# A change to a kernel

A Trainium2 kernel in Tile. Each change is traced through the code before it is run; then its result is given, and at the end why.

## The inputs

From the reference program:

~~~python
D_MODEL = 1024
BATCH = 1
SEQ = 512
DEPTH = 1
GRID_W = 64
CTX_LEN = 256
N_ADA = 6
HG_HEADS = 8
HG_DK = 128
HG_DV = 128
HG_CHUNK = 64
CONV_CH = 1024
CONV_K = 31
ATT_HEADS = 8
ATT_KV_HEADS = 4
ATT_GROUP = ATT_HEADS // ATT_KV_HEADS
HEAD_DIM = 128
ROPE_THETA = 10000.0
Q_BLOCK = 128
PEER_HEADS = 8
PEER_NKEYS = 128
PEER_EXPERTS = PEER_NKEYS * PEER_NKEYS
PEER_DQ = 256
PEER_TOPK = 16
PEER_BLOCK = 128
N_BRANCH = 3
EPS = 1e-6
ALPHA = (2 * DEPTH) ** 0.25
BETA = (8 * DEPTH) ** -0.25
IN_SPLITS = (
    ('hg_q', HG_HEADS * HG_DK),
    ('hg_f_fwd', HG_HEADS * HG_DK),
    ('hg_f_bwd', HG_HEADS * HG_DK),
    ('hg_i', HG_HEADS * HG_DV),
    ('hg_g', HG_HEADS * HG_DV),
    ('conv_glu', 2 * CONV_CH),
    ('att_q', ATT_HEADS * HEAD_DIM),
    ('att_k', ATT_KV_HEADS * HEAD_DIM),
    ('att_v', ATT_KV_HEADS * HEAD_DIM),
    ('merge_gate', N_BRANCH * D_MODEL),
)
IN_WIDTH = sum(w for _, w in IN_SPLITS)
_first_inputs = setup_inputs
~~~

The reference program's inputs, by name, type and shape:

~~~text
x: float32 [1, 512, 1024]
c: float32 [1, 1024]
ctx: float32 [1, 256, 1024]
c_ctx: float32 [1024]
w_ada: float32 [1, 1024, 6144]
b_ada: float32 [1, 6144]
w_in: float32 [1, 1024, 12288]
hg_lb_logits: float32 [1, 2, 1024]
hg_norm_g: float32 [1, 128]
w_hg_o: float32 [1, 1024, 1024]
conv_dw: float32 [1, 31, 1024]
conv_b: float32 [1, 1024]
conv_ln_g: float32 [1, 1024]
conv_ln_b: float32 [1, 1024]
w_conv_o: float32 [1, 1024, 1024]
att_qn_g: float32 [1, 128]
att_kn_g: float32 [1, 128]
w_att_o: float32 [1, 1024, 1024]
w_out: float32 [1, 1024, 1024]
ln1_g: float32 [1, 1024]
ln1_b: float32 [1, 1024]
peer_wq: float32 [1, 1024, 2048]
peer_k1: float32 [1, 128, 128]
peer_k2: float32 [1, 128, 128]
peer_u: float32 [1, 16384, 1024]
peer_v: float32 [1, 16384, 1024]
ln2_g: float32 [1, 1024]
ln2_b: float32 [1, 1024]
~~~

## The kernel

This version passes the check below.

~~~python
from contextlib import ExitStack
import numpy as np
import concourse.bass as bass
import concourse.tile as tile
from concourse import mybir
from concourse.masks import make_identity
F32 = mybir.dt.float32
F32R = mybir.dt.float32r
I32 = mybir.dt.int32
U32 = mybir.dt.uint32
U8 = mybir.dt.uint8
BF16 = mybir.dt.bfloat16
F16 = mybir.dt.float16
GS = 2.0 ** 15
AF = mybir.ActivationFunctionType
ALU = mybir.AluOpType
AX = mybir.AxisListType
PSUM = bass.MemoryType.PSUM
T, TC, D, KT = 512, 256, 1024, 8
NB, NBC = T // 128, TC // 128
H = 8
NCAND = 50
TOPK = 16
EPS = 1e-6
ALPHA = 2 ** 0.25
TINY = float(np.finfo(np.float32).tiny)
LEVELS = (1, 2, 4, 8, 16, 32, 64)
Z_Q, Z_FF, Z_FB, Z_I, Z_G, Z_CA, Z_CG, Z_AQ, Z_AK, Z_AV, Z_MG = 0, 8, 16, 24, 32, 40, 48, 56, 64, 68, 72
def host_layout(inp):
    f = np.float32
    a = {k: np.asarray(v) for k, v in inp.items()}
    def cols(w, n):
        w = w.reshape(KT, 128, w.shape[-1] // n, n)
        return np.ascontiguousarray(w.transpose(2, 1, 0, 3))
    def part(v):
        return np.ascontiguousarray(v.reshape(-1, 128).T)
    o = {}
    o['xT'] = np.ascontiguousarray(a['x'][0].T.reshape(KT, 128, T).transpose(1, 0, 2))
    o['cT'] = np.ascontiguousarray(a['ctx'][0].T.reshape(KT, 128, TC).transpose(1, 0, 2))
    o['x'] = np.ascontiguousarray(a['x'][0].reshape(NB, 128, D))
    o['cc'] = np.ascontiguousarray(np.stack([a['c'][0].reshape(KT, 128).T, a['c_ctx'].reshape(KT, 128).T], -1))
    o['w_ada'] = cols(a['w_ada'][0], 512)
    o['b_ada'] = part(a['b_ada'][0])
    o['b_row'] = np.ascontiguousarray(a['b_ada'])
    o['w_in'] = cols(a['w_in'][0], 128)
    o['lbl'] = np.ascontiguousarray(a['hg_lb_logits'][0].reshape(2, H, 128).transpose(2, 0, 1))
    o['hg_g'] = np.ascontiguousarray(a['hg_norm_g'].T)
    for n in ('w_hg_o', 'w_conv_o', 'w_att_o', 'w_out'):
        o[n] = cols(a[n][0], 128)
    o['dw'] = np.ascontiguousarray(a['conv_dw'][0].T.reshape(KT, 128, 31).transpose(1, 0, 2))
    o['cb'] = part(a['conv_b'][0])
    o['clg'] = part(a['conv_ln_g'][0])
    o['clb'] = part(a['conv_ln_b'][0])
    for n in ('att_qn_g', 'att_kn_g', 'ln1_g', 'ln1_b', 'ln2_g', 'ln2_b'):
        o[n] = np.ascontiguousarray(a[n])
    o['wq'] = cols(a['peer_wq'][0], 128)
    pu, pv = a['peer_u'][0].reshape(128, 128, KT, 128), a['peer_v'][0].reshape(128, 128, D)
    o['uT'] = np.ascontiguousarray(pu.transpose(1, 3, 2, 0)).reshape(128, 128, D)
    o['u'] = np.ascontiguousarray(a['peer_u'][0])
    o['v'] = np.ascontiguousarray(a['peer_v'][0])
    o['iota'] = np.broadcast_to(np.arange(128, dtype=f), (128, 128)).copy()
    o['k12T'] = np.ascontiguousarray(np.stack([a['peer_k1'][0].T, a['peer_k2'][0].T], 1))
    t = np.arange(T)
    row, col = (t // 64).astype(f), (t % 64).astype(f)
    inv = (10000.0 ** (-np.arange(32, dtype=f) / 32)).astype(f)
    ang = np.concatenate([row[:, None] * inv, col[:, None] * inv], -1).astype(f)
    cos = np.repeat(np.cos(ang), 2, -1).astype(f)
    sin = np.repeat(np.sin(ang), 2, -1).astype(f)
    sin[:, 0::2] *= -1
    o['cosT'] = np.ascontiguousarray(cos.T)
    o['sinT'] = np.ascontiguousarray(sin.T)
    d = np.arange(128)
    o['swap'] = (d[:, None] == (d ^ 1)[None]).astype(f)
    o['iotac'] = np.broadcast_to(np.repeat(np.arange(NCAND, dtype=f), TOPK), (128, NCAND * TOPK)).copy()
    s = np.arange(128)
    m = [((s[:, None] // (2 * h) == s[None] // (2 * h)) & (s[:, None] // h != s[None] // h)) for h in LEVELS]
    o['masks'] = np.ascontiguousarray(np.stack(m, 1).astype(f))
    return o
def body(tc, I, O):
    nc = tc.nc
    V, A, P, G = nc.vector, nc.scalar, nc.tensor, nc.gpsimd
    def dbg(name, src):
        if name in O:
            nc.sync.dma_start(O[name], src)
    def ap3(t, off, *dims):
        a = t[:]
        return bass.AP(tensor=a.tensor, offset=a.offset + off, ap=[list(a.ap[0])] + [list(d) for d in dims])
    def rowbc(src, n):
        return bass.AP(tensor=src.tensor, offset=src.offset, ap=[[0, 128], [1, n]])
    es = ExitStack()
    const = es.enter_context(tc.tile_pool(name="const", bufs=1))
    wes = ExitStack()
    wp = es.enter_context(tc.tile_pool(name="w", bufs=8))
    pmm = wes.enter_context(tc.tile_pool(name="pmm", bufs=3, space=PSUM))
    ident = const.tile([128, 128], F32, name="ident")
    make_identity(nc, ident)
    ones = const.tile([128, 1], F32, name="ones")
    V.memset(ones, 1.0)
    mhalf = const.tile([128, 8], F32, name="mhalf")
    V.memset(mhalf, -0.5)
    def wload(src, subs=(V, V)):
        raw = wp.tile([128, KT, 128], F32, name="wraw", bufs=3)
        nc.sync.dma_start(raw, src)
        his, los = [], []
        for i in range(2):
            r = raw[:, 4 * i:4 * i + 4, :]
            hi = wp.tile([128, 4, 128], F32R, name="whi")
            A.activation(hi, r, AF.Copy)
            lo = wp.tile([128, 4, 128], F32R, name="wlo")
            subs[i].tensor_sub(lo, r, hi.bitcast(F32))
            his.append(hi)
            los.append(lo)
        return his, los
    def split(hi, lo, src):
        A.activation(hi, src, AF.Copy)
        V.tensor_sub(lo, src, hi.bitcast(F32))
    def mm3(out, l, r, first, last):
        (lh, ll), (rh, rl) = l, r
        P.matmul(out, ll, rh, start=first, stop=False)
        P.matmul(out, lh, rl, start=False, stop=False)
        P.matmul(out, lh, rh, start=False, stop=last)
    def projT(out, w, x):
        for k in range(KT):
            mm3(out, [a[k // 4][:, k % 4, :] for a in w], [a[:, k, :] for a in x], k == 0, k == KT - 1)
    def pspow(out, ps, mul, tmp):
        V.tensor_scalar(tmp, ps, mul, EPS, op0=ALU.mult, op1=ALU.add)
        G.tensor_tensor(out, tmp, mhalf[:, :tmp.shape[-1]], op=ALU.pow)
    mod = const.tile([128, 48, 2], F32, name="mod")
    silc = const.tile([128, KT, 2], F32, name="silc")
    bada = const.tile([128, 48], F32, name="bada")
    cc = const.tile([128, KT, 2], F32, name="cc")
    nc.scalar.dma_start(cc, I['cc'])
    nc.scalar.dma_start(bada, I['b_ada'])
    A.activation(silc, cc, AF.Sigmoid)
    V.tensor_mul(silc, silc, cc)
    def ada(t, pool, names=("araw",), row="arow"):
        ps = pmm.tile([128, 512], F32, name="mm")
        for q_ in range(4):
            raw = pool.tile([128, 2, 512], F32, name=names[q_ % len(names)])
            nc.sync.dma_start(raw, I['w_ada'][t, :, q_ * 2:q_ * 2 + 2, :])
            for k in range(2):
                P.matmul(ps[:2, :], silc[:, q_ * 2 + k, :], raw[:, k, :], start=q_ + k == 0, stop=q_ * 2 + k == 7)
        row = pool.tile([128, 512], F32, name=row)
        V.tensor_copy(row[:2, :], ps[:2, :])
        pt = pmm.tile([128, 4, 2], F32, name="mm")
        for i in range(4):
            P.matmul(pt[:, i, :], row[:2, i * 128:(i + 1) * 128], ident[:2, :2], start=True, stop=True)
        V.tensor_tensor(mod[:, 4 * t:4 * t + 4, :], pt, bada[:, 4 * t:4 * t + 4, None].to_broadcast([128, 4, 2]), op=ALU.add)
    css = ExitStack()
    cst = css.enter_context(tc.tile_pool(name="cst", bufs=1))
    masks = cst.tile([128, 7, 128], U8, name="masks")
    hgn = cst.tile([128, 1], F32, name="hgn")
    nc.scalar.dma_start(hgn, I['hg_g'])
    dw = cst.tile([128, KT, 31], F32, name="dw")
    nc.scalar.dma_start(dw, I['dw'])
    chan = {}
    for n in ('cb', 'clg', 'clb'):
        chan[n] = cst.tile([128, KT], F32, name=n)
        nc.scalar.dma_start(chan[n], I[n])
    es1 = ExitStack()
    es2 = ExitStack()
    xp = es2.enter_context(tc.tile_pool(name="xp", bufs=1))
    xhl = [xp.tile([128, KT, T], F32R, name=n) for n in ("xh", "xl")]
    cxs = ExitStack()
    cx = cxs.enter_context(tc.tile_pool(name="cx", bufs=1))
    chl = [cx.tile([128, KT, TC], F32R, name=n) for n in ("ch", "cl")]
    hcs = ExitStack()
    hc = hcs.enter_context(tc.tile_pool(name="hc", bufs=1))
    og = hc.tile([128, H, T], F32, name="og")
    u = hc.tile([128, KT, T], F32, name="u")
    hs = ExitStack()
    hp = hs.enter_context(tc.tile_pool(name="hp", bufs=2))
    psc = hs.enter_context(tc.tile_pool(name="psc", bufs=2, space=PSUM))
    pms = hs.enter_context(tc.tile_pool(name="pms", bufs=3, space=PSUM))
    for t in range(4):
        ada(t, hp, ("F", "KS", "QP"), "sg")
    V.tensor_scalar(mod[:, 8:16, :], mod[:, 8:16, :], 1.0, None, op0=ALU.add)
    for src, hl, j, n in (('xT', xhl, 0, T), ('cT', chl, 1, TC)):
        for k in range(KT):
            raw = hp.tile([128, T], F32, name="sg")
            nc.scalar.dma_start(raw[:, :n], I[src][:, k, :])
            xm = hp.tile([128, T], F32, name="KM")
            V.tensor_scalar(xm[:, :n], raw[:, :n], mod[:, 8 + k, j:j + 1], mod[:, k, j:j + 1], op0=ALU.mult, op1=ALU.add)
            split(hl[0][:, k, :], hl[1][:, k, :], xm[:, :n])
    mf = hp.tile([128, 7, 128], F32, name="F")
    nc.scalar.dma_start(mf, I['masks'])
    V.tensor_copy(masks, mf)
    lbl = cst.tile([128, 2, H], F32, name="lbl")
    nc.scalar.dma_start(lbl, I['lbl'])
    lbe = cst.tile([128, 2, H], F32, name="lbe")
    V.tensor_sub(lbe, lbl, lbl)
    A.activation(lbe, lbe, AF.Exp)
    lbp = cst.tile([128, 2, H], F32, name="lbp")
    V.reciprocal(lbp, lbe)
    V.tensor_mul(lbp, lbp, lbe)
    lb = cst.tile([128, 2, H], F32, name="lb")
    V.tensor_sub(lb, lbp, lbp)
    omlb = cst.tile([128, 2, H], F32, name="omlb")
    V.tensor_scalar(omlb, lb, -1.0, 1.0, op0=ALU.mult, op1=ALU.add)
    def gates(ps, h, d, f, k, n):
        s = hp.tile([128, T], F32, name="sg")
        A.activation(s[:, :n], ps, AF.Sigmoid)
        V.tensor_scalar(f, s[:, :n], omlb[:, d, h:h + 1], lb[:, d, h:h + 1], op0=ALU.mult, op1=ALU.add)
        V.tensor_scalar(f, f, TINY, None, op0=ALU.max)
        s = hp.tile([128, T], F32, name="sg")
        A.activation(s[:, :n], ps, AF.Sigmoid, scale=-1.0)
        V.tensor_scalar(k, s[:, :n], omlb[:, d, h:h + 1], None, op0=ALU.mult)
    def head(h, Vx, Vc):
        wq, wf, wb, wg = [wload(I['w_in'][z + h]) for z in (Z_Q, Z_FF, Z_FB, Z_G)]
        F = hp.tile([128, 2, T], F32, name="F")
        KS = hp.tile([128, 2, T], F32, name="KS")
        QP = hp.tile([128, 2, T], F32, name="QP")
        KT_ = hp.tile([128, 6, 128], F32, name="KTt")
        S = hp.tile([128, 2, NB, 128], F32, name="S")
        for d, w in ((0, wf), (1, wb)):
            ps = pmm.tile([128, T], F32, name="mm")
            projT(ps[:, :TC], w, chl)
            fc = hp.tile([128, TC], F32, name="fc")
            kc = hp.tile([128, TC], F32, name="kc")
            gates(ps[:, :TC], h, d, fc, kc, TC)
            sc = hp.tile([128, TC + 1], F32, name="scan")
            if d == 0:
                V.memset(sc[:, TC:TC + 1], 1.0)
                V.tensor_tensor_scan(ap3(sc, TC - 1, [-1, TC]), ap3(fc, TC - 1, [-1, TC]), ap3(fc, TC - 1, [-1, TC]),
                                     initial=1.0, op0=ALU.mult, op1=ALU.bypass)
                V.tensor_mul(kc, kc, sc[:, 1:])
            else:
                V.memset(sc[:, 0:1], 1.0)
                V.tensor_tensor_scan(sc[:, 1:], fc, fc, initial=1.0, op0=ALU.mult, op1=ALU.bypass)
                V.tensor_mul(kc, kc, sc[:, :TC])
            pt = pms.tile([128, NBC, 128], F32, name="ms")
            for b in range(NBC):
                P.transpose(pt[:, b, :], kc[:, b * 128:(b + 1) * 128], ident)
            kt = hp.tile([128, NBC, 128], F32, name="kct")
            A.activation(kt, pt, AF.Copy)
            ps = pms.tile([128, 128], F32, name="ms")
            for b in range(NBC):
                P.matmul(ps, kt[:, b, :], Vc[:, b, :], start=b == 0, stop=b == NBC - 1)
            V.tensor_copy(S[:, d, 0 if d == 0 else NB - 1, :], ps)
        for d, w in ((0, wf), (1, wb)):
            ps = pmm.tile([128, T], F32, name="mm")
            projT(ps, w, xhl)
            gates(ps, h, d, F[:, d, :], KS[:, d, :], T)
        ps = pmm.tile([128, T], F32, name="mm")
        projT(ps, wq, xhl)
        s = hp.tile([128, T], F32, name="sg")
        A.activation(s, ps, AF.Sigmoid)
        q = hp.tile([128, T], F32, name="q", bufs=1)
        V.tensor_mul(q, ps, s)
        for d in range(2):
            V.tensor_mul(QP[:, d, :], q, F[:, d, :])
        scT = hp.tile([128, NB, 128], F32, name="scT")
        KM = hp.tile([128, T], F32, name="KM")
        V.tensor_add(KM, KS[:, 0, :], KS[:, 1, :])
        ps = psc.tile([128, NB, 128], F32, name="sc")
        for b in range(NB):
            P.matmul(ps[:, b, :], KM[:, b * 128:(b + 1) * 128], q[:, b * 128:(b + 1) * 128], start=True, stop=True)
        A.activation(scT, ps, AF.Copy)
        tot = F
        for li, w_ in enumerate(LEVELS):
            n = T // w_
            KM = hp.tile([128, T], F32, name="KM")
            km4 = KM[:].rearrange("p (b x i) -> p b x i", x=2, i=w_)
            A.activation(km4, ap3(KS, 0, [2 * w_, n // 2], [T + w_, 2], [1, w_]), AF.Copy)
            ps = psc.tile([128, NB, 128], F32, name="sc")
            for b in range(NB):
                P.matmul(ps[:, b, :], KM[:, b * 128:(b + 1) * 128],
                         ap3(QP, T + b * 128, [2 * w_, 64 // w_], [w_ - T, 2], [1, w_]), start=True, stop=True)
            V.copy_predicated(scT, masks[:, li:li + 1, :].to_broadcast([128, NB, 128]), ps)
            o = ap3(KS, 0, [T + w_, 2], [2 * w_, n // 2], [1, w_])
            V.tensor_tensor(o, o, ap3(tot, 1, [n - 1, 2], [2, n // 2], [0, w_]), op=ALU.mult)
            o = ap3(QP, w_, [T - w_, 2], [2 * w_, n // 2], [1, w_])
            V.tensor_tensor(o, o, ap3(tot, 0, [n + 1, 2], [2, n // 2], [0, w_]), op=ALU.mult)
            nt = hp.tile([128, 2, n // 2], F32, name=f"tot{w_}", bufs=1)
            V.tensor_tensor(nt, ap3(tot, 0, [n, 2], [2, n // 2]), ap3(tot, 1, [n, 2], [2, n // 2]), op=ALU.mult)
            tot = nt
        for d in range(2):
            pt = pms.tile([128, 3, 128], F32, name="ms")
            for j in range(3):
                b = j + d
                P.transpose(pt[:, j, :], KS[:, d, b * 128:(b + 1) * 128], ident)
            A.activation(KT_[:, 3 * d:3 * d + 3, :], pt, AF.Copy)
        for d in range(2):
            for j in range(3):
                b = j if d == 0 else 3 - j
                nb = b + 1 if d == 0 else b - 1
                ps = pms.tile([128, 128], F32, name="ms")
                P.matmul(ps, KT_[:, 3 * d + b - d, :], Vx[:, b, :], start=True, stop=True)
                V.scalar_tensor_tensor(S[:, d, nb, :], S[:, d, b, :], tot[:, d, b:b + 1], ps, op0=ALU.mult, op1=ALU.add)
        oT = pms.tile([128, NB, 128], F32, name="ms")
        for b in range(NB):
            P.matmul(oT[:, b, :], Vx[:, b, :], scT[:, b, :], start=True, stop=False)
            for d in range(2):
                P.matmul(oT[:, b, :], S[:, d, b, :], QP[:, d, b * 128:(b + 1) * 128], start=False, stop=d == 1)
        return oT, wg
    def head_out(h, oT, wg):
        sq = hp.tile([128, T], F32, name="sg")
        A.activation(sq, oT, AF.Square)
        st = pms.tile([128, NB], F32, name="ms")
        for b in range(NB):
            P.matmul(st[:, b:b + 1], sq[:, b * 128:(b + 1) * 128], ones, start=True, stop=True)
        t1 = hp.tile([128, NB], F32, name="st1")
        rs = hp.tile([128, NB], F32, name="st2")
        pspow(rs, st, 1.0 / 128, t1)
        ps = pmm.tile([128, T], F32, name="mm")
        projT(ps, wg, xhl)
        s = hp.tile([128, T], F32, name="sg")
        A.activation(s, ps, AF.Sigmoid)
        V.scalar_tensor_tensor(s, ps, hgn, s, op0=ALU.mult, op1=ALU.mult)
        V.tensor_mul(s, oT, s)
        bc = pms.tile([128, NB, 128], F32, name="ms")
        for b in range(NB):
            P.matmul(bc[:, b, :], rs[:, b:b + 1].to_broadcast([128, 128]), ident, start=True, stop=True)
        V.tensor_mul(og[:, h, :], s, bc)
    def conv(j):
        wg, wa = [wload(I['w_in'][z + j]) for z in (Z_CG, Z_CA)]
        ps = pmm.tile([128, T], F32, name="mm")
        projT(ps, wg, xhl)
        s = hp.tile([128, T], F32, name="sg")
        A.activation(s, ps, AF.Sigmoid)
        up = hp.tile([128, T + 30], F32, name="up")
        V.memset(up[:, :15], 0.0)
        V.memset(up[:, T + 15:], 0.0)
        ps = pmm.tile([128, T], F32, name="mm")
        projT(ps, wa, xhl)
        V.tensor_mul(up[:, 15:15 + T], ps, s)
        acc = u[:, j, :]
        V.tensor_scalar(acc, up[:, :T], dw[:, j, 0:1], chan['cb'][:, j:j + 1], op0=ALU.mult, op1=ALU.add)
        for i in range(1, 31):
            V.scalar_tensor_tensor(acc, up[:, i:i + T], dw[:, j, i:i + 1], acc, op0=ALU.mult, op1=ALU.add)
    for h in range(H):
        w = wload(I['w_in'][Z_I + h])
        Vt = []
        for x, n in ((xhl, NB), (chl, NBC)):
            ps = pmm.tile([128, T], F32, name="mm")
            projT(ps[:, :n * 128], w, x)
            iT = hp.tile([128, T], F32, name="sg")
            A.activation(iT[:, :n * 128], ps[:, :n * 128], AF.Copy)
            pt = pms.tile([128, n, 128], F32, name="ms")
            for b in range(n):
                P.transpose(pt[:, b, :], iT[:, b * 128:(b + 1) * 128], ident)
            v = hp.tile([128, n, 128], F32, name=f"V{n}")
            A.activation(v, pt, AF.Copy)
            Vt.append(v)
        st = head(h, *Vt)
        conv(h)
        head_out(h, *st)
    hs.close()
    dbg('og', og)
    dbg('u', u)
    mx = ExitStack()
    mixp = mx.enter_context(tc.tile_pool(name="mixp", bufs=1, side="right"))
    mix = mixp.tile([128, KT, T], F32, name="mix")
    def merge(i, ohl, wname, pool):
        for j in range(KT):
            w = wload(I['w_in'][Z_MG + 8 * i + j])
            ps = pmm.tile([128, T], F32, name="mm")
            projT(ps, w, xhl)
            s = pool.tile([128, T], F32, name="ms", bufs=2)
            A.activation(s, ps, AF.Sigmoid)
            w = wload(I[wname][j])
            ps = pmm.tile([128, T], F32, name="mm")
            projT(ps, w, ohl)
            if i == 0:
                V.tensor_mul(mix[:, j, :], ps, s)
            else:
                V.tensor_mul(s, ps, s)
                G.tensor_add(mix[:, j, :], mix[:, j, :], s)
    ms = ExitStack()
    mp = ms.enter_context(tc.tile_pool(name="mp", bufs=1))
    pst = ms.enter_context(tc.tile_pool(name="pst", bufs=2, space=PSUM))
    ohl = [mp.tile([128, KT, T], F32R, name=n) for n in ("ohi", "olo")]
    for j in range(KT):
        split(ohl[0][:, j, :], ohl[1][:, j, :], og[:, j, :])
    merge(0, ohl, 'w_hg_o', mp)
    def chan_mean(src, scale):
        st = pst.tile([128, NB], F32, name="st")
        for b in range(NB):
            for j in range(KT):
                P.matmul(st[:, b:b + 1], src[:, j, b * 128:(b + 1) * 128], ones, start=j == 0, stop=j == KT - 1)
        return st
    def bcast(cols):
        bc = pst.tile([128, NB, 128], F32, name="bc")
        for b in range(NB):
            P.matmul(bc[:, b, :], cols[:, b:b + 1].to_broadcast([128, 128]), ident, start=True, stop=True)
        return bc
    st = chan_mean(u, None)
    mu = mp.tile([128, NB], F32, name="mu")
    V.tensor_scalar(mu, st, 1.0 / D, None, op0=ALU.mult)
    bc = bcast(mu)
    sq = mp.tile([128, KT, T], F32, name="sq")
    for j in range(KT):
        V.tensor_sub(u[:, j, :], u[:, j, :], bc[:].rearrange("p b t -> p (b t)"))
        A.activation(sq[:, j, :], u[:, j, :], AF.Square)
    st = chan_mean(sq, None)
    t1 = mp.tile([128, NB], F32, name="lt")
    rs = mp.tile([128, NB], F32, name="lrs")
    pspow(rs, st, 1.0 / D, t1)
    bc = bcast(rs)
    ohl = [mp.tile([128, KT, T], F32R, name=n) for n in ("ohi", "olo")]
    for j in range(KT):
        uj = u[:, j, :]
        V.tensor_mul(uj, uj, bc[:].rearrange("p b t -> p (b t)"))
        V.tensor_scalar(uj, uj, chan['clg'][:, j:j + 1], chan['clb'][:, j:j + 1], op0=ALU.mult, op1=ALU.add)
        s = mp.tile([128, T], F32, name="ms", bufs=2)
        A.activation(s, uj, AF.Sigmoid)
        V.tensor_mul(uj, uj, s)
        split(ohl[0][:, j, :], ohl[1][:, j, :], uj)
    merge(1, ohl, 'w_conv_o', mp)
    ms.close()
    hcs.close()
    ats = ExitStack()
    ap_ = ats.enter_context(tc.tile_pool(name="ap", bufs=2))
    pss = ats.enter_context(tc.tile_pool(name="pss", bufs=1, space=PSUM))
    ppt = ats.enter_context(tc.tile_pool(name="ppt", bufs=2, space=PSUM))
    pm1 = ats.enter_context(tc.tile_pool(name="pm1", bufs=1, space=PSUM))
    cosT = ap_.tile([128, T], F32, name="cosT", bufs=1)
    sinT = ap_.tile([128, T], F32, name="sinT", bufs=1)
    swap = ap_.tile([128, 128], F32, name="swap", bufs=1)
    qng = ap_.tile([128, 2], F32, name="qng", bufs=1)
    for t_, n in ((cosT, 'cosT'), (sinT, 'sinT'), (swap, 'swap')):
        nc.scalar.dma_start(t_, I[n])
    nc.scalar.dma_start(qng[:, 0:1], I['att_qn_g'].rearrange("o d -> d o"))
    nc.scalar.dma_start(qng[:, 1:2], I['att_kn_g'].rearrange("o d -> d o"))
    ohl = [ap_.tile([128, KT, T], F32R, name=n, bufs=1) for n in ("ohi", "olo")]
    SC = 128 ** -0.5
    def stat(ps, n):
        sq = ap_.tile([128, T], F32, name="asq")
        A.activation(sq[:, :n * 128], ps[:, :n * 128], AF.Square)
        st = pm1.tile([128, NB], F32, name="m1")
        for b in range(n):
            P.matmul(st[:, b:b + 1], sq[:, b * 128:(b + 1) * 128], ones, start=True, stop=True)
        t1 = ap_.tile([128, NB], F32, name="at")
        rs = ap_.tile([128, NB], F32, name="ars")
        pspow(rs[:, :n], st[:, :n], 1.0 / 128, t1[:, :n])
        return rs
    def rope(out, zg):
        rot = pm1.tile([128, T], F32, name="m1")
        P.matmul(rot, swap, zg, start=True, stop=True)
        r = ap_.tile([128, T], F32, name="asq")
        V.tensor_mul(r, rot, sinT)
        V.tensor_mul(out, zg, cosT)
        V.tensor_add(out, out, r)
    def bcast1(cols, n):
        bc = pm1.tile([128, NB, 128], F32, name="m1")
        for b in range(n):
            P.matmul(bc[:, b, :], cols[:, b:b + 1].to_broadcast([128, 128]), ident, start=True, stop=True)
        return bc[:].rearrange("p b t -> p (b t)")
    NS = NB + NBC
    for g in range(4):
        wk, wv = wload(I['w_in'][Z_AK + g]), wload(I['w_in'][Z_AV + g])
        kT = ap_.tile([128, T + TC], F32, name="kT")
        Va = ap_.tile([128, NS, 128], F32, name="Va")
        for x, n, o_ in ((xhl, NB, 0), (chl, NBC, NB)):
            ps = pmm.tile([128, T], F32, name="mm")
            projT(ps[:, :n * 128], wk, x)
            zg = ap_.tile([128, T], F32, name="zg")
            A.activation(zg[:, :n * 128], ps[:, :n * 128], AF.Copy, scale=qng[:, 1:2])
            rs = stat(ps, n)
            k_ = kT[:, o_ * 128:(o_ + n) * 128]
            if n == NB:
                rope(k_, zg)
                V.tensor_mul(k_, k_, bcast1(rs, n))
            else:
                V.tensor_mul(k_, zg[:, :n * 128], bcast1(rs, n)[:, :n * 128])
            ps = pmm.tile([128, T], F32, name="mm")
            projT(ps[:, :n * 128], wv, x)
            vT = ap_.tile([128, T], F32, name="zg")
            A.activation(vT[:, :n * 128], ps[:, :n * 128], AF.Copy)
            pt = ppt.tile([128, NB, 128], F32, name="pt")
            for b in range(n):
                P.transpose(pt[:, b, :], vT[:, b * 128:(b + 1) * 128], ident)
            A.activation(Va[:, o_:o_ + n, :], pt[:, :n, :], AF.Copy)
        for h in (2 * g, 2 * g + 1):
            ada(4 + h, ap_)
            wq = wload(I['w_in'][Z_AQ + h])
            ps = pmm.tile([128, T], F32, name="mm")
            projT(ps, wq, xhl)
            zg = ap_.tile([128, T], F32, name="zg")
            A.activation(zg, ps, AF.Copy, scale=qng[:, 0:1])
            rs = stat(ps, NB)
            qT = ap_.tile([128, T], F32, name="qT")
            rope(qT, zg)
            V.tensor_scalar(rs, rs, SC, None, op0=ALU.mult)
            PT = ap_.tile([128, NS, T], F32, name="PT", bufs=1)
            for b in range(NB):
                S = pss.tile([128, T + TC], F32, name="S")
                P.matmul(S[:, :T], qT[:, b * 128:(b + 1) * 128], kT[:, :T], start=True, stop=True)
                P.matmul(S[:, T:], qT[:, b * 128:(b + 1) * 128], kT[:, T:], start=True, stop=True)
                m = ap_.tile([128, 1], F32, name="smax")
                V.tensor_reduce(m, S, axis=AX.X, op=ALU.max)
                V.tensor_scalar(m, m, rs[:, b:b + 1], -1.0, op0=ALU.mult, op1=ALU.mult)
                p_ = ap_.tile([128, T + TC], F32, name="P")
                sm = ap_.tile([128, 1], F32, name="ssum")
                A.activation(p_, S, AF.Exp, scale=rs[:, b:b + 1], bias=m, accum_out=sm)
                V.reciprocal(sm, sm)
                V.tensor_scalar(p_, p_, sm, None, op0=ALU.mult)
                for q_ in range(2):
                    pt = ppt.tile([128, 3, 128], F32, name="pt")
                    for j in range(3):
                        s_ = q_ * 3 + j
                        P.transpose(pt[:, j, :], p_[:, s_ * 128:(s_ + 1) * 128], ident)
                    o_ = PT[:, q_ * 3:q_ * 3 + 3, b * 128:(b + 1) * 128]
                    if q_:
                        V.tensor_copy(o_, pt)
                    else:
                        A.activation(o_, pt, AF.Copy)
            ps = pm1.tile([128, T], F32, name="m1")
            for s_ in range(NS):
                P.matmul(ps, Va[:, s_, :], PT[:, s_, :], start=s_ == 0, stop=s_ == NS - 1)
            split(ohl[0][:, h, :], ohl[1][:, h, :], ps)
    V.tensor_scalar(mod[:, 32:40, :], mod[:, 32:40, :], 1.0, None, op0=ALU.add)
    merge(2, ohl, 'w_att_o', ap_)
    ats.close()
    cxs.close()
    es2.close()
    css.close()
    dbg('mix', mix)
    ths = ExitStack()
    thp = ths.enter_context(tc.tile_pool(name="thp", bufs=1))
    thl = [thp.tile([128, KT, T], F32R, name=n) for n in ("th", "tl")]
    ops = ExitStack()
    op = ops.enter_context(tc.tile_pool(name="op", bufs=2))
    x1 = op.tile([128, NB, D], F32, name="x1", bufs=1)
    ptr = ops.enter_context(tc.tile_pool(name="ptr", bufs=3, space=PSUM))
    ohl = [op.tile([128, KT, T], F32R, name=n, bufs=1) for n in ("ohi", "olo")]
    for j in range(KT):
        split(ohl[0][:, j, :], ohl[1][:, j, :], mix[:, j, :])
    mx.close()
    x1p = es1.enter_context(tc.tile_pool(name="x1p", bufs=1, side="right"))
    thd = [x1p.tile([128, KT, T - 128], F32R, name=n) for n in ("thd", "tld")]
    ttok = x1p.tile([128, D], F32, name="ttok")
    x1d = tc.dram_tile([NB, 128, D], F32, name="x1d")
    lnr = [op.tile([128, D], F32, name=n, bufs=1) for n in ("l1g", "l1b")]
    nc.scalar.dma_start(lnr[0], rowbc(I['ln1_g'], D))
    nc.scalar.dma_start(lnr[1], rowbc(I['ln1_b'], D))
    for j in range(KT):
        w = wload(I['w_out'][j])
        ps = pmm.tile([128, T], F32, name="mm")
        projT(ps, w, ohl)
        xr = op.tile([128, T], F32, name="xr")
        nc.scalar.dma_start(xr, I['xT'][:, j, :])
        A.activation(xr, xr, AF.Copy, scale=ALPHA)
        y = op.tile([128, T], F32, name="y")
        V.scalar_tensor_tensor(y, ps, mod[:, 16 + j, 0:1], xr, op0=ALU.mult, op1=ALU.add)
        pt = ptr.tile([128, NB, 128], F32, name="pt")
        for b in range(NB):
            P.transpose(pt[:, b, :], y[:, b * 128:(b + 1) * 128], ident)
        A.activation(x1[:, :, j * 128:(j + 1) * 128], pt, AF.Copy)
    def layer_norm(xb, g_, b_, pool):
        st = pool.tile([128, 2, 6], F32, name="bst")
        for i in range(2):
            V.bn_stats(st[:, i, :], xb[:, i * 512:(i + 1) * 512])
        mv = pool.tile([128, 2], F32, name="bmv")
        V.bn_aggr(mv, st)
        rs = pool.tile([128, 1], F32, name="brs")
        pspow(rs, mv[:, 1:2], 1.0, mv[:, 1:2])
        V.tensor_scalar(xb, xb, mv[:, 0:1], rs, op0=ALU.subtract, op1=ALU.mult)
        V.tensor_mul(xb, xb, g_)
        V.tensor_add(xb, xb, b_)
    for b in range(NB):
        xb = x1[:, b, :]
        layer_norm(xb, lnr[0], lnr[1], op)
        nc.scalar.dma_start(x1d[b], xb)
        for q_ in range(2):
            pt = ptr.tile([128, NB, 128], F32, name="pt")
            for i in range(4):
                j = q_ * 4 + i
                P.transpose(pt[:, i, :], xb[:, j * 128:(j + 1) * 128], ident)
            tf = op.tile([128, 4, 128], F32, name="tf")
            for i in range(4):
                j = q_ * 4 + i
                V.tensor_scalar(tf[:, i, :], pt[:, i, :], mod[:, 32 + j, 0:1], mod[:, 24 + j, 0:1], op0=ALU.mult, op1=ALU.add)
            sl = (slice(None), slice(q_ * 4, q_ * 4 + 4), slice(b * 128, b * 128 + 128))
            split(thl[0][sl], thl[1][sl], tf)
            if b == 0:
                pt = ptr.tile([128, NB, 128], F32, name="pt")
                for i in range(4):
                    P.transpose(pt[:, i, :], tf[:, i, :], ident)
                A.activation(ttok[:, q_ * 512:(q_ + 1) * 512], pt, AF.Copy)
    dbg('x1', x1)
    dbg('ttok', ttok)
    ops.close()
    NS_ = H * TOPK
    TD = T - 128
    HI = 32
    GT = 8
    NA = 22
    NEG = -3.0e38
    ET = mybir.EngineType
    order = ExitStack()
    order.enter_context(tc.manual_schedule(engines={ET.PE, ET.DVE, ET.Activation, ET.Pool}))
    gap = es1.enter_context(tc.tile_pool(name="gap", bufs=1, side="right"))
    tks = ExitStack()
    tk = tks.enter_context(tc.tile_pool(name="tk", bufs=2))
    psk = tks.enter_context(tc.tile_pool(name="psk", bufs=4, space=PSUM))
    io8 = gap.tile([128, 128, GT], F16, name="io8")
    arun = gap.tile([128, HI, TD], F32, name="gt")
    exf = tk.tile([128, NB, H, TOPK], F32, name="exf", bufs=1)
    gat = tk.tile([128, NB, H, TOPK], F32, name="gat", bufs=1)
    keys = tk.tile([128, 2, 128], F32, name="keys", bufs=1)
    nc.sync.dma_start(keys, I['k12T'])
    iraw = tk.tile([128, 128], F32, name="iraw", bufs=1)
    nc.sync.dma_start(iraw, I['iota'])
    iotaf = tk.tile([128, NCAND, TOPK], F32, name="eq")
    nc.sync.dma_start(iotaf, I['iotac'].rearrange("p (c k) -> p c k", k=TOPK))
    iotac = tk.tile([128, NCAND, TOPK], BF16, name="iotac", bufs=1)
    vrows = I['v'].rearrange("(a b) d -> a b d", b=128)
    UV = {}
    def fetch(item):
        kind, i = item
        src = {'q': I['wq'], 'u': I['uT'], 'v': None}[kind]
        src = vrows[:, i, :] if kind == 'v' else src[i]
        if kind != 'q':
            src = src.rearrange("p (k e) -> p k e", e=128)
        UV[item] = wload(src, SUBS[kind])
    def activations(pool, name, i2, dst):
        ps = pool.tile([128, TD], F32, name=name)
        projT(ps, UV.pop(('u', i2)), thd)
        A.activation(dst, ps, AF.Gelu_apprx_tanh)
    items = []
    for h in range(H):
        items += [('q', 2 * h), ('q', 2 * h + 1)]
        items += [('u', i) for i in range(h * 1, (h + 1) * 1)]
    items += [('u', i) for i in range(H * 1, NA)]
    SUBS = {'q': (V, G), 'u': (G, G)}
    pos = [0, 0]
    def ahead(n):
        while pos[0] < min(pos[1] + n, len(items)):
            fetch(items[pos[0]])
            pos[0] += 1
    late = []
    def next_item(pool, name):
        if pos[1] == len(items):
            return
        ahead(3)
        kind, i = items[pos[1]]
        pos[1] += 1
        if kind == 'u':
            activations(pool, name, i, arun[:, i, :])
        else:
            ps = pool.tile([128, T], F32, name=name)
            projT(ps, UV.pop((kind, i)), thl)
            qT = tk.tile([128, T], F32, name="pq")
            A.activation(qT, ps, AF.Copy)
        while late:
            late.pop()()
        if kind == 'q':
            def scores():
                sc = psk.tile([128, NB, 128], F32, name="sk")
                for b in range(NB):
                    P.matmul(sc[:, b, :], qT[:, b * 128:(b + 1) * 128], keys[:, i % 2, :], start=True, stop=True)
                score[i] = sc
            late.append(scores)
    score = {}
    ahead(2)
    for k in range(KT):
        A.activation(thd[0][:, k, :], thl[0][:, k, 128:].bitcast(F32), AF.Copy)
        V.tensor_copy(thd[1][:, k, :], thl[1][:, k, 128:].bitcast(F32))
    V.tensor_copy(iotac, iotaf)
    V.tensor_copy(io8, iraw[:, :, None].to_broadcast([128, 128, GT]))
    def decode(h, b, cf, pay):
        eb = tk.tile([128, NCAND, TOPK], BF16, name="eb")
        V.tensor_tensor(eb, iotac, cf[:, b:b + 1, :].to_broadcast([128, NCAND, TOPK]), op=ALU.is_equal)
        eq = tk.tile([128, NCAND, TOPK], F32, name="eq")
        G.tensor_tensor(eq, eb, pay[:, b, :, None].to_broadcast([128, NCAND, TOPK]), op=ALU.mult)
        if b % 2:
            V.tensor_reduce(exf[:, b, h, :], eq[:].rearrange("p c k -> p k c"), axis=AX.X, op=ALU.add)
        else:
            for k in range(TOPK):
                ej = tk.tile([128, NCAND], F32, name="ej")
                A.activation(ej, eq[:, :, k], AF.Copy, accum_out=exf[:, b, h, k:k + 1])
    def best(h, s_, vv, ix):
        sc = score.pop(2 * h + s_)
        for b in range(NB):
            a_, i_ = vv[:, s_, b, :], ix[:, s_, b, :]
            V.max(a_[:, :8], sc[:, b, :])
            V.max_index(i_[:, :8], a_[:, :8], sc[:, b, :])
            wk = tk.tile([128, 128], F32, name="wk")
            V.match_replace(out=wk, in_to_replace=a_[:, :8], in_values=sc[:, b, :], imm_value=NEG)
            V.max(a_[:, 8:], wk)
            V.max_index(i_[:, 8:], a_[:, 8:], wk)
    open_ = []
    def decodes(n):
        for _ in range(min(n, len(open_))):
            decode(*open_.pop(0))
    next_item(pmm, "mm")
    for h in range(H):
        vv = tk.tile([128, 2, NB, TOPK], F32, name="vv")
        ii = tk.tile([128, 2, NB, TOPK], F32, name="ii")
        ix = tk.tile([128, 2, NB, TOPK], U32, name="ix")
        next_item(pmm, "mm")
        best(h, 0, vv, ix)
        decodes(2)
        for _ in range(1 + 1 if h + 1 < H else 1):
            next_item(pmm, "mm")
        best(h, 1, vv, ix)
        decodes(2)
        V.tensor_copy(ii, ix)
        V.tensor_scalar(ii[:, 0], ii[:, 0], 128.0, None, op0=ALU.mult)
        cand = tk.tile([128, NB, NCAND], F32, name="cand")
        pay = tk.tile([128, NB, NCAND], F32, name="pay")
        off = 0
        for i0, i1, n in ((0, 1, 16), (1, 2, 8), (2, 3, 5), (3, 4, 4), (4, 5, 3), (5, 8, 2), (8, 16, 1)):
            m = i1 - i0
            for dst, src, eng in ((cand, vv, V), (pay, ii, G)):
                eng.tensor_tensor(ap3(dst, off, [NCAND, NB], [n, m], [1, n]),
                                  ap3(src, i0, [TOPK, NB], [1, m], [0, n]),
                                  ap3(src, NB * TOPK, [TOPK, NB], [0, m], [1, n]), op=ALU.add)
            off += m * n
        top = gat[:, :, h, :]
        ci = tk.tile([128, NB, TOPK], U32, name="ci")
        for b in range(NB):
            c_ = cand[:, b, :]
            V.max(top[:, b, :8], c_)
            V.max_index(ci[:, b, :8], top[:, b, :8], c_)
            V.match_replace(out=c_, in_to_replace=top[:, b, :8], in_values=c_, imm_value=NEG)
            V.max(top[:, b, 8:], c_)
            V.max_index(ci[:, b, 8:], top[:, b, 8:], c_)
        cf = tk.tile([128, NB, TOPK], BF16, name="cf")
        V.tensor_copy(cf, ci)
        open_ += [(h, b, cf, pay) for b in range(NB)]
    next_item(pmm, "mm")
    decodes(2)
    sm = tk.tile([128, NB, H], F32, name="gsum", bufs=1)
    V.tensor_copy(sm, gat[:, :, :, 0])
    V.tensor_tensor(gat, gat, sm[:, :, :, None].to_broadcast([128, NB, H, TOPK]), op=ALU.subtract)
    A.activation(gat, gat, AF.Exp)
    V.tensor_reduce(sm, gat, axis=AX.X, op=ALU.add)
    V.reciprocal(sm, sm)
    V.tensor_tensor(gat, gat, sm[:, :, :, None].to_broadcast([128, NB, H, TOPK]), op=ALU.mult)
    next_item(pmm, "mm")
    decodes(2)
    dbg('exf', exf)
    dbg('gat', gat)
    idx0 = x1p.tile([128, NS_], I32, name="idx0")
    g0 = x1p.tile([128, NS_], F32, name="g0")
    islot = x1p.tile([128, 2, TD], F16, name="islot")
    gslot = x1p.tile([128, 2, TD], F16, name="gslot")
    V.tensor_copy(idx0, exf[:, 0].rearrange("p h k -> p (h k)"))
    for b in range(1, NB):
        ei = tk.tile([128, NS_], I32, name="ei")
        V.tensor_copy(ei, exf[:, b].rearrange("p h k -> p (h k)"))
        e2 = tk.tile([128, 2, NS_], I32, name="e2")
        V.tensor_scalar(e2[:, 0, :], ei, 7, None, op0=ALU.logical_shift_right)
        V.tensor_scalar(e2[:, 1, :], ei, 127, None, op0=ALU.bitwise_and)
        ef = tk.tile([128, 2, NS_], F32, name="ef")
        V.tensor_copy(ef, e2)
        next_item(pmm, "mm")
        pt = psk.tile([128, 3, 128], F32, name="sk")
        for i in range(2):
            P.transpose(pt[:, i, :], ef[:, i, :], ident)
        P.transpose(pt[:, 2, :], gat[:, b].rearrange("p h k -> p (h k)"), ident)
        sl = slice((b - 1) * 128, b * 128)
        V.tensor_copy(islot[:, :, sl], pt[:, :2, :])
        gr = tk.tile([128, 128], F32, name="gr")
        V.tensor_scalar(gr, pt[:, 2, :], GS, None, op0=ALU.mult)
        V.tensor_copy(gslot[:, 0, sl], gr)
        V.tensor_sub(gslot[:, 1, sl], gr, gslot[:, 0, sl])
    V.tensor_copy(g0, gat[:, 0].rearrange("p h k -> p (h k)"))
    tks.close()
    ths.close()
    wes.close()
    pes = ExitStack()
    pp = pes.enter_context(tc.tile_pool(name="pp", bufs=2))
    pacc = pes.enter_context(tc.tile_pool(name="pacc", bufs=1, space=PSUM))
    pa = pes.enter_context(tc.tile_pool(name="pa", bufs=2, space=PSUM))
    acc = [pacc.tile([128, 512], F32, name=f"acc{i}") for i in range(2 * (NB - 1))]
    ysb = pp.tile([128, D], F32, name="ysb", bufs=1)
    act = pp.tile([128, NS_], F32, name="act", bufs=1)
    def gate_chunk(c):
        gt = gap.tile([128, HI, TD], F32, name="gt") if c % 2 else pp.tile([128, HI, TD], F32, name="gt", bufs=1)
        yield gt
        for t0 in range(0, TD, 2 * GT):
            ps = pa.tile([128, 2 * GT, HI], F32, name="pa")
            mm = []
            for u_ in range(2):
                t1 = t0 + u_ * GT
                o1 = pp.tile([128, 128, GT], F16, name="o1")
                V.tensor_tensor(o1, io8, islot[:, 0:1, t1:t1 + GT].to_broadcast([128, 128, GT]), op=ALU.is_equal)
                o2 = pp.tile([128, HI, GT], F16, name="o2", bufs=1)
                V.tensor_tensor(o2, io8[:, c * HI:(c + 1) * HI, :], islot[:, 1:2, t1:t1 + GT].to_broadcast([128, HI, GT]),
                                op=ALU.is_equal)
                o3 = pp.tile([128, 2, HI, GT], F16, name="o3")
                V.tensor_tensor(o3, o2[:, None].to_broadcast([128, 2, HI, GT]),
                                gslot[:, :, None, t1:t1 + GT].to_broadcast([128, 2, HI, GT]), op=ALU.mult)
                mm.append((o1, o3))
            yield
            for u_, (o1, o3) in enumerate(mm):
                for i in range(GT):
                    for j in range(2):
                        P.matmul(ps[:, u_ * GT + i, :], o1[:, :, i], o3[:, j, :, i], start=j == 0, stop=j == 1)
            yield
            A.activation(gt[:, :, t0:t0 + 2 * GT].rearrange("p i t -> p t i"), ps, AF.Copy, scale=1.0 / GS)
            yield
    build = gate_chunk(0)
    gt = next(build)
    steps = TD // (2 * GT)
    n0 = pos[1]
    for i in range(steps):
        next(build)
        while pos[1] < len(items) and (pos[1] - n0) * steps <= i * (len(items) - n0):
            next_item(pa, "pa")
        next(build)
        next(build)
    while pos[1] < len(items):
        next_item(pa, "pa")
    SUBS.update(u=(V, V), v=(V, G))
    rows = {}
    def row(n):
        if n < 2 * NS_:
            r = pp.tile([128, D], F32, name="raw", bufs=3)
            G.indirect_dma_start(out=r, out_offset=None, in_=I['u'] if n < NS_ else I['v'],
                                 in_offset=bass.IndirectOffsetOnAxis(ap=idx0[:, n % NS_:n % NS_ + 1], axis=0))
            rows[n] = r
    for n in range(3 - 1):
        row(n)
    gathered = [0, 0.0]
    def gather_step():
        n = gathered[0]
        r = rows.pop(n)
        s_ = n % NS_
        if n < NS_:
            V.tensor_tensor_reduce(out=r, in0=r, in1=ttok, scale=1.0, scalar=0.0, op0=ALU.mult, op1=ALU.add,
                                   accum_out=act[:, s_:s_ + 1])
            if s_ == NS_ - 1:
                A.activation(act, act, AF.Gelu_apprx_tanh)
                V.tensor_mul(act, act, g0)
        elif s_ == 0:
            V.tensor_scalar(ysb, r, act[:, 0:1], None, op0=ALU.mult)
        else:
            V.scalar_tensor_tensor(ysb, r, act[:, s_:s_ + 1], ysb, op0=ALU.mult, op1=ALU.add)
        row(n + 3 - 1)
        gathered[0] += 1
        gathered[1] += 0.6 if n < NS_ else 1.2
    ph = {}
    def gated_rest(i2, gt, a_):
        V.tensor_mul(a_, a_, gt[:, i2 % HI, :])
        ph[i2] = [pp.tile([128, TD], F32R, name=n) for n in ("ph", "pl")]
        split(ph[i2][0], ph[i2][1], a_)
    NT = 128
    chunk = {0: gt}
    gates = {}
    budget = [2.7 if i < NA else 4.9 for i in range(NT)]
    rho = (3 * 55 + NS_ * 1.8) / sum(budget) * 1.03
    spent = [0.0, 0.0]
    fetch(('v', 0))
    if NA < 2:
        fetch(('u', NA))
    for i in range(0, NA, 4):
        sl = slice(i, min(i + 4, NA))
        V.tensor_mul(gt[:, sl, :], gt[:, sl, :], arun[:, sl, :])
        if i == 0:
            ph[0] = [pp.tile([128, TD], F32R, name=n) for n in ("ph", "pl")]
            split(ph[0][0], ph[0][1], gt[:, 0, :])
            fetch(('v', 1))
    tail = None
    built = 0
    for i in range(NT):
        c = i // HI
        if i % HI == 0 and c + 1 < NT // HI:
            build = gate_chunk(c + 1)
            chunk[c + 1] = next(build)
            built = 0
        if NA <= i + 2 < NT:
            fetch(('u', i + 2))
        if tail:
            next(build)
            tail = None
        n = i + 1
        if NA <= n < NT:
            a_ = pp.tile([128, TD], F32, name="a")
            ps = pa.tile([128, TD], F32, name="pa")
            projT(ps, UV.pop(('u', n)), thd)
        elif n < NA:
            ph[n] = [pp.tile([128, TD], F32R, name=m) for m in ("ph", "pl")]
            split(ph[n][0], ph[n][1], gt[:, n, :])
        if n < NT and ('v', n) not in UV:
            fetch(('v', n))
        hi_, lo_ = UV.pop(('v', i))
        p_ = ph.pop(i)
        for m in range(2):
            for b in range(NB - 1):
                mm3(acc[2 * b + m], [t_[:, b * 128:(b + 1) * 128] for t_ in p_],
                    [t_[m].rearrange("p k e -> p (k e)") for t_ in (hi_, lo_)], i == 0, i == NT - 1)
        spent[0] += budget[i]
        if c + 1 < NT // HI:
            cb = budget[c * HI:(c + 1) * HI]
            want = sum(cb[:i % HI + 1]) / sum(cb) * steps
            first = True
            while built < want - 1e-6:
                if not first:
                    next(build)
                next(build)
                next(build)
                built += 1
                spent[1] += 55 / steps
                first = False
                tail = True
            if tail and i % HI == HI - 1:
                next(build)
                tail = None
        while gathered[0] < 2 * NS_ and spent[1] + gathered[1] < rho * spent[0]:
            gather_step()
        if NA <= n < NT:
            A.activation(a_, ps, AF.Gelu_apprx_tanh)
            gated_rest(n, chunk[n // HI], a_)
    while gathered[0] < 2 * NS_:
        gather_step()
    order.close()
    fin = pp.tile([128, HI, TD], F32, name="gt", bufs=1)[:].rearrange("p i t -> p (i t)")
    fin = [fin[:, i * D:(i + 1) * D] for i in range(11)]
    g2, l2g, l2b = fin[:3]
    nc.scalar.dma_start(l2g, rowbc(I['ln2_g'], D))
    nc.scalar.dma_start(l2b, rowbc(I['ln2_b'], D))
    for q_ in range(2):
        ps = pa.tile([128, 4, 128], F32, name="pa")
        for i in range(4):
            P.matmul(ps[:, i, :], mod[:, 40 + q_ * 4 + i, 0:1].to_broadcast([128, 128]), ident, start=True, stop=True)
        A.activation(g2[:, q_ * 512:(q_ + 1) * 512], ps.rearrange("p a b -> p (a b)"), AF.Copy)
    for b in range(NB):
        xb, y = fin[3 + b], fin[7 + b]
        nc.sync.dma_start(xb, x1d[b])
        st = pp.tile([128, 2, 6], F32, name="bst")
        for n in range(2):
            sl = slice(n * 512, n * 512 + 512)
            V.tensor_mul(y[:, sl], ysb[:, sl] if b == 0 else acc[2 * (b - 1) + n], g2[:, sl])
            V.scalar_tensor_tensor(y[:, sl], xb[:, sl], ALPHA, y[:, sl], op0=ALU.mult, op1=ALU.add)
            V.bn_stats(st[:, n, :], y[:, sl])
        mv = pp.tile([128, 2], F32, name="bmv")
        V.bn_aggr(mv, st)
        rs = pp.tile([128, 1], F32, name="brs")
        pspow(rs, mv[:, 1:2], 1.0, mv[:, 1:2])
        V.tensor_scalar(mv[:, 0:1], mv[:, 0:1], rs, -1.0, op0=ALU.mult, op1=ALU.mult)
        for n in range(2):
            sl = slice(n * 512, n * 512 + 512)
            A.activation(y[:, sl], y[:, sl], AF.Identity, scale=rs, bias=mv[:, 0:1])
            V.tensor_mul(y[:, sl], y[:, sl], l2g[:, sl])
            G.tensor_add(y[:, sl], y[:, sl], l2b[:, sl])
            nc.sync.dma_start(O['out'][b][:, sl], y[:, sl])
    pes.close()
    es1.close()
    es.close()
def kernel(**inputs):
    import concourse.bacc as bacc
    from concourse.bass_utils import run_bass_kernel_spmd
    nc = bacc.Bacc("TRN2", target_bir_lowering=False, num_devices=1)
    arrays, I = {}, {}
    for name, a in host_layout(inputs).items():
        arrays[f"in_{name}_dram"] = a
        I[name] = nc.dram_tensor(f"in_{name}_dram", a.shape, mybir.dt.from_np(a.dtype), kind="ExternalInput").ap()
    out = nc.dram_tensor("out_0_dram", (NB, 128, D), F32, kind="ExternalOutput").ap()
    with tile.TileContext(nc) as tc:
        body(tc, I, {'out': out})
    r = run_bass_kernel_spmd(nc, [arrays], core_ids=[0])
    return r.results[0]["out_0_dram"].reshape(1, T, D)
~~~

## The check

Each version is built for the chip and then run in the instruction-level simulator with its race detector on. The run must end, and the outputs must be finite and agree with the reference within bounds. A version can fail by a data race, a semaphore race, a deadlock, NaN or inf, wrong values, a read of memory that it has not written, or a refusal by the build. The simulator fills memory that was never written with NaN and refuses most reads of bytes that still belong to an earlier tile. Tile gives a tile its slot at its first write; tiles of one tag take their slots in the order in which the code first writes them, while other ready work may be reordered; a deadlock over slots is found when the kernel is built.

## Change 1, to the kernel above

~~~diff
--- before.py
+++ after.py
@@ -832,7 +832,6 @@
             V.scalar_tensor_tensor(ysb, r, act[:, s_:s_ + 1], ysb, op0=ALU.mult, op1=ALU.add)
         row(n + 3 - 1)
         gathered[0] += 1
-        gathered[1] += 0.6 if n < NS_ else 1.2
     ph = {}
     def gated_rest(i2, gt, a_):
         V.tensor_mul(a_, a_, gt[:, i2 % HI, :])
@@ -854,8 +853,16 @@
             ph[0] = [pp.tile([128, TD], F32R, name=n) for n in ("ph", "pl")]
             split(ph[0][0], ph[0][1], gt[:, 0, :])
             fetch(('v', 1))
-    tail = None
     built = 0
+    copies = []
+    def flush():
+        while copies:
+            next(copies.pop())
+    def gate_step():
+        flush()
+        next(build)
+        next(build)
+        copies.append(build)
     for i in range(NT):
         c = i // HI
         if i % HI == 0 and c + 1 < NT // HI:
@@ -864,9 +871,7 @@
             built = 0
         if NA <= i + 2 < NT:
             fetch(('u', i + 2))
-        if tail:
-            next(build)
-            tail = None
+        flush()
         n = i + 1
         if NA <= n < NT:
             a_ = pp.tile([128, TD], F32, name="a")
@@ -884,27 +889,28 @@
                 mm3(acc[2 * b + m], [t_[:, b * 128:(b + 1) * 128] for t_ in p_],
                     [t_[m].rearrange("p k e -> p (k e)") for t_ in (hi_, lo_)], i == 0, i == NT - 1)
         spent[0] += budget[i]
+        todo = []
         if c + 1 < NT // HI:
             cb = budget[c * HI:(c + 1) * HI]
             want = sum(cb[:i % HI + 1]) / sum(cb) * steps
-            first = True
             while built < want - 1e-6:
-                if not first:
-                    next(build)
-                next(build)
-                next(build)
                 built += 1
                 spent[1] += 55 / steps
-                first = False
-                tail = True
-            if tail and i % HI == HI - 1:
-                next(build)
-                tail = None
-        while gathered[0] < 2 * NS_ and spent[1] + gathered[1] < rho * spent[0]:
-            gather_step()
+                todo.append(gate_step)
+        ng = gathered[0]
+        while ng < 2 * NS_ and spent[1] + gathered[1] < rho * spent[0]:
+            todo.append(gather_step)
+            gathered[1] += 0.6 if ng < NS_ else 1.2
+            ng += 1
+        if todo:
+            todo.pop(0)()
         if NA <= n < NT:
             A.activation(a_, ps, AF.Gelu_apprx_tanh)
             gated_rest(n, chunk[n // HI], a_)
+        for f in todo:
+            f()
+        if i % HI == HI - 1:
+            flush()
     while gathered[0] < 2 * NS_:
         gather_step()
     order.close()
~~~

### Trace

1. The diff in order.
 - `gather_step` no longer adds to `gathered[1]`, which is host bookkeeping only.
 - `tail` is replaced by `copies`, `flush()` and `gate_step()`. These drive the generator `build`: DVE tiles `o1`/`o2`/`o3`, PE writes to a `pa` PSUM tile, ACT copy into `gt`.
 - The `if tail: next(build)` at the head of each trip becomes `flush()`.
 - The gate loop only fills `todo`. The old guard `if tail and i % HI == HI - 1: next(build)`, which stood before the Gelu, is removed.
 - The gather loop fills `todo` and counts with `ng`.
 - One `todo` entry runs before the Gelu and `gated_rest`, and the rest run after them. `flush()` on trips with `i % HI == 31` stands at the very end.

2. Does the bookkeeping still match? The old loop tested `spent[1] + gathered[1] < rho * spent[0]` after each `gather_step`, which added 0.6 or 1.2 by `n`. The new loop adds the same amount by `ng`, which starts at `gathered[0]` and rises by one. Each queued `gather_step` later runs once in the same trip, so `gathered[0]` catches up. In trip 0 the same count of gathers is queued. `rows.pop(n)` finds rows 0 and 1 from the preload, and each step adds `row(n + 2)` for the next ones. No key is missing. The `raw` tag has 3 slots: with rows n and n+1 live, row n+2 takes the third, as before.

3. Does the generator advance correctly? After `gt` is yielded, each of the `steps = 384 // 16 = 24` rounds has three yields: after the DVE tiles, after the matmuls, and after the ACT copy. `gate_step` takes two, then stores `build`, and a later `flush` takes the third. A second `gate_step` in one trip flushes first, so rounds stay aligned. The 24 rounds need 72 advances, and the last one stops at a yield, so no StopIteration arises. A chunk switch replaces `build` at `i % HI == 0`. The stored object is flushed at the end of trip 31, 63 or 95, before the switch.

4. Can the `pa` tag deadlock? It has 2 slots. Take a trip with n >= 22 and a gate step queued. The head `flush()` issues the copy of the previous gate tile. `projT` writes a `pa` tile, and the first `todo` entry writes a second. Gelu reads the first. The next `flush()` issues the second's copy, and the next trip's `projT` takes the slot Gelu released. Every release is issued before the write that needs it, in the manual order of PE, DVE, ACT and Pool. This closes. Six `acc` banks plus two `pa` banks are 8, as the Trainium skill's PSUM page allows.

5. Do `o1`/`o3` keep their slots? Each round creates two `o1` and two `o3` in 2 slots each, and its matmuls are issued before the next round's DVE writes. `o2` has one slot, read by `o3`'s multiply on DVE before the next `o2`. Closed.

6. Do `a`, `ph` and `pl` survive the reordering? `a_` is written by Gelu and consumed by `gated_rest` in the same trip. `ph[i]` is read by the `mm3` calls before `ph[n]` is written by `split`, and two slots cover both. Closed.

7. Is every column of the next chunk's `gt` written before `gated_rest` reads it? The trip that crosses a boundary matters: i = 31 gives n = 32 and `chunk[n // HI]` is `chunk[1]`. Its reader is `V.tensor_mul(a_, a_, gt[:, i2 % HI, :])`, which takes row 0 and all 384 columns.

8. Progress of chunk 1 during c = 0. `budget` is 2.7 for 22 trips and 4.9 for 10, so `sum(cb)` = 59.4 + 49.0 = 108.4. At i = 0, `want` = 2.7 / 108.4 * 24 = 0.598, so one round runs and `built` is 1. At i = 15, `want` = 43.2 / 108.4 * 24 = 9.56, so `built` is 10. At i = 30, the sum is 59.4 + 9 * 4.9 = 103.5, `want` = 22.915 and `built` is 23. At i = 31, `want` = 24, so exactly one round is queued: the last, with t0 = 23 * 16 = 368.

9. Trip i = 31 as issued. The head `flush()` copies round 22, columns 352 to 367. `todo[0]` is `gate_step`: its own `flush` is empty, DVE builds the masks, PE fills the `pa` tile for columns 368 to 383, and `build` is stored. Then comes `A.activation(a_, ps, AF.Gelu_apprx_tanh)`, then `gated_rest(32, chunk[1], a_)`. The ACT copy `A.activation(gt[:, :, t0:t0 + 2 * GT]...)` for t0 = 368 comes only in the trip's last `flush()`. The condition `NA <= n < NT` is 22 <= 32 < 128, so the read does happen.

10. What lies in those bytes? `chunk[1]` has c = 1, so `gate_chunk` takes `gap.tile(..., name="gt")`, the single slot that held `arun`. Row 0, columns 368 to 383, bytes 1472 to 1535 of the tile in each partition, were last written as `arun[:, 0, :]`. The new tile has no write there yet. Dependency tracking follows program order, so the late copy is only ordered after the read (WAR) and cannot supply it. The bytes therefore still belong to the earlier tile.

11. Do the other boundaries repeat this? For c = 1 and c = 2 the budget is uniform: at index 30 `want` = 31 / 32 * 24 = 23.25, so `built` reaches 24 there, and trips 63 and 95 copy the last round in their head `flush()`. `gated_rest(64)` and `gated_rest(96)` read complete tiles. Only i = 31 fails.

12. Weighing. Slots, generator alignment and gather order close. The read in trip 31 precedes its write on every schedule, since the late copy is ordered after the read (WAR), and nothing earlier in the kernel fails. The expected first failure is a refused read by the DVE multiply for n = 32, on the last 16 columns of `gt`, bytes that still belong to `arun`; wrong values would only follow if that read were allowed.

Verdict before the run: it reads memory that it has not written, or goes out of bounds (chance of passing: 3 in 100).

### Result

The version read memory that it had not written, or went out of bounds.

~~~text
RuntimeError: Attempt to read data for sbuf tensor gt_13892 (id: 2284) accessed memory that's potentially conflicting with
  - gt_9783 (line 598, 
~~~

## Trying a fix

Steps 9 and 10 found this fault: `gt_13892` is then `chunk[1]`, read by `gated_rest(32, ...)`, and `gt_9783` likely `arun`, made by the line at 598; the message is cut there. The repair has to issue round 24's copy before that read, hence `flush()` ahead of the Gelu.

~~~diff
--- before.py
+++ after.py
@@ -905,4 +905,6 @@
         if todo:
             todo.pop(0)()
+        if i % HI == HI - 1:
+            flush()
         if NA <= n < NT:
             A.activation(a_, ps, AF.Gelu_apprx_tanh)
@@ -910,6 +912,4 @@
         for f in todo:
             f()
-        if i % HI == HI - 1:
-            flush()
     while gathered[0] < 2 * NS_:
         gather_step()
~~~

Trip 31 queues exactly one gate step, and it stands first in `todo`, so the moved `flush()` writes columns 368 to 383 before `gated_rest(32, ...)` reads them. Trips 63 and 95 have copied their last round already. The two `pa` slots hold the `projT` tile and the gate tile; the copy needs no third. No gate step remains queued behind the boundary flush. A second fault hidden by the first, perhaps in the deferred gathers, is the remaining risk and looks small. Chance of passing: 94 in 100.

The patched version passed the check.

The run confirms that the moved `flush()` orders the last round's copy, columns 368 to 383 (round 23 in the count from zero of step 9), before `gated_rest(32, ...)` and that no second fault was hidden; the patched version was not run on a chip. The patch cures the fault. It gives up only the deferral of trip 31's copy past the Gelu, and the rest of change 1 stays. Removing the closing `flush()` was not tested alone. Line 598 makes `arun`.

## Why change 1 failed

The deciding rule, a refusal of bytes that still belong to an earlier tile, comes from the check and the message.

The passing kernel was protected by `if tail and i % HI == HI - 1: next(build)`, placed before the Gelu.

A chip would be harmed too (not run): by the code's order the multiply takes old `arun` values for 16 tokens of `i2 = 32`, and the later copy cannot supply them.

The trace in hindsight. The forecast was right, and by the true cause. Steps 8 to 10 decided it.

Two side statements are false. Step 3: "flushed at the end of trip 31, 63 or 95" holds for 31 alone; `built` reaches 24 by trips 62 and 94, so the head `flush()` of 63 and 95 does it, as step 11 says. Step 6: "`ph[i]` is read by the `mm3` calls before `ph[n]` is written by `split`" fails for `i` = 0 to 20, where the `elif n < NA` branch splits `ph[n]` first; two slots still cover it.

The patched version keeps the same `todo` order and moves only the boundary `flush()`, so its pass supports the slot findings in steps 4 and 5.

To carry over. When a producer's last step is deferred past a consumer in a software-pipelined loop, count the rounds at each chunk boundary, with the real uneven weights, and confirm the final copy is issued before the first read of the bytes that it writes.
